# A change to a kernel

A Trainium2 kernel in raw Bass. Each change is traced through the code before it is run; then its result is given, and at the end why.

## The inputs

From the reference program:

~~~python
D_MODEL = 1024
BATCH = 1
SEQ = 256
DEPTH = 2
N_MIXERS = 4
EPS = 1e-6
F32 = jnp.float32
OUT_SCALE = 0.5
A_HEADS = 4
A_DQK = 128
A_DV = 256
A_CHUNK = 64
A_IN = 2 * A_HEADS * A_DQK + 2 * A_HEADS * A_DV + 2 * A_HEADS
B_HEADS = 8
B_DH = 128
B_BLOCK = 256
B_TOPK = 3
B_QBLOCK = 128
ROPE_THETA = 500000.0
ROPE_DIMS = B_DH // 4
B_IN = 3 * B_HEADS * B_DH
C_HEADS = 4
C_DK = D_MODEL // C_HEADS
C_DV = 2 * C_DK
C_CHUNK = 128
C_ROPE_THETA = 10000.0
C_IN = 2 * C_HEADS * C_DK + 2 * C_HEADS * C_DV
D_RNN = D_MODEL
D_BLOCKS = 4
D_BW = D_RNN // D_BLOCKS
D_CONV = 4
LRU_C = 8.0
D_FF = ((8 * D_MODEL // 3 + 255) // 256) * 256
N_LAYERS_A = len(range(0, DEPTH, N_MIXERS))
N_LAYERS_B = len(range(1, DEPTH, N_MIXERS))
N_LAYERS_C = len(range(2, DEPTH, N_MIXERS))
N_LAYERS_D = len(range(3, DEPTH, N_MIXERS))
DEPTH_2 = 1
HEAD_DIM = 64
ROPE_THETA_2 = 10000.0
RMS_EPS = 1e-6
NEG_INF = -1e30
BLOCK = 128
A_Q_HEADS = 8
A_KV_HEADS = 2
A_GROUP = A_Q_HEADS // A_KV_HEADS
def setup_inputs(seed=0):
    out = dict(first_inputs(seed))
    for name, value in second_inputs(seed + 1).items():
        if name != "x":
            out[name + "_2"] = value
    return out
def setup_inputs(seed=0):
    import zlib
    import numpy as np
    out = dict(_drawn_inputs(seed))
    spreads = {}
    factors = {'norm_mix': 3.448,
     'norm_ffn': 3.502,
     'a_g_out': 7.305,
     'b_g_q': 8.0,
     'b_g_k': 8.0,
     'sink_a_2': 8.0,
     'qn_a_2': 21.551,
     'kn_a_2': 8.0,
     'conv_b_2': 25.464,
     'filt_f1_2': 14.333,
     'qn_c_2': 3.26,
     'kn_c_2': 3.014,
     'lam_q1_2': 22.335,
     'lam_q2_2': 17.674,
     'subln_c_2': 20.346,
     'filt_b2_2': 2.686,
     'filt_f2_2': 8.0,
     'hy_d_2': 4.791,
     'lam_k2_2': 3.092,
     'norm2_g_2': 8.0}
    for name, (base, spread) in spreads.items():
        noise = np.random.default_rng([zlib.crc32(name.encode()), seed]).standard_normal(out[name].shape)
        drawn = base * np.exp(spread * noise) if base else spread * noise
        out[name] = jnp.asarray(drawn.astype(out[name].dtype))
    for name, factor in factors.items():
        out[name] = (out[name] * factor).astype(out[name].dtype)
    return out
~~~

## The kernel

This version passes the check below. Parts that the changes do not touch are left out, as marked.

~~~python
from contextlib import ExitStack
import math
import numpy as np
import concourse.bass as bass
from concourse import mybir
F32 = mybir.dt.float32
F32R = mybir.dt.float32r
I32 = mybir.dt.int32
ALU = mybir.AluOpType
ACT = mybir.ActivationFunctionType
AXX = mybir.AxisListType.X
P = 128
S = 256
NT = S // P
DM = 1024
KT = DM // P
EPS = 1e-6
# ... lines 18 to 25 left out
WQ, CH = 8, 4
HD = 64
# ... lines 28 to 30 left out
C2 = float(np.float32(TWO_PI - C1))
C3 = float(np.float32(TWO_PI - C1 - C2))
# ... lines 33 to 39 left out
FFN_UNITS = 4 + 6 * (FB - 1) + 2
# ... lines 41 to 43 left out
U_C = U_F1 + FFN_UNITS
U_GA = U_C + 4 * 8
# ... lines 46 to 55 left out
IN_BLOCKS = ([(U_A + 4 * i, 512, 2 * (i % 2)) for i in range(6)]
             + [(U_B + 4 * i, 512, 2 * (i % 2)) for i in range(6)]
             + [(U_C + 4 * i, C_COLS[i][1], C_BANKS[i]) for i in range(8)]
# ... lines 59 to 67 left out
W_UNITS = (34, 36, 38, 40, 42, 44, 46, 48, 50)
W_STEPS = [U_C + n for n in W_UNITS]
# ... lines 70 to 81 left out
for _name, _n in (("ident", P), ("ones", P), ("sel", AH * P), ("zT", S), ("nrmw", 4), ("inv", BROT // 2), ("maskA", S),
                  ("cosC", NT * HD // 2), ("sinC", NT * HD // 2), ("maskB", 384), ("maskW", NT * S),
# ... lines 84 to 88 left out
def constants():
# ... lines 90 to 112 left out
    invc = (np.float32(10000.0) ** (-np.arange(0, HD, 2, dtype=np.float32) / np.float32(HD))).astype(np.float32)
    angc = (pos[:, None] * invc[None, :]).astype(np.float32).astype(np.float64)
    put("cosC", np.cos(angc).reshape(NT, P, HD // 2).transpose(1, 0, 2))
    put("sinC", np.sin(angc).reshape(NT, P, HD // 2).transpose(1, 0, 2))
# ... lines 117 to 140 left out
for _name, _n in (("bg", 8), ("gq", BD), ("gk", BD), ("qa", HD), ("ka", HD), ("qc", HD), ("kc", HD),
                  ("sink", WQ), ("lq1", HD), ("lk1", HD), ("lq2", HD), ("lk2", HD)):
# ... lines 143 to 145 left out
W_H = 20016
N_WORK = W_H + 2 * 4 * HW
def build(nc, D, out):
    with ExitStack() as ctx:
        def sb(name, shape, dt=F32):
            return ctx.enter_context(nc.sbuf_tensor(name, shape, dt))
        sems = {}
        def sem(name):
            if name not in sems:
                sems[name] = ctx.enter_context(nc.semaphore(name))
            return sems[name]
# ... lines 157 to 177 left out
        rq_a = sb("rq_a", [P, 64])
        rq_t = sb("rq_t", [P, 64])
        sm = sb("sm", [P, 512])
        work_at = -(-nc.sbuf_base // 32) * 32
        work = sb("work", [P, N_WORK])
        obh = nc.alloc_sbuf_tensor_at("obh", [P, 4, S], F32R, offset=work_at + 4 * 4608)
        obl = nc.alloc_sbuf_tensor_at("obl", [P, 4, S], F32R, offset=work_at + 4 * (W_H + 1024))
        ps = [ctx.enter_context(nc.psum_tensor(f"ps{i}", [P, 512], F32)) for i in range(8)]
# ... lines 186 to 240 left out
        C_pd = W(1536, 3072).rearrange("p (t n) -> p t n", t=NT)
# ... lines 242 to 253 left out
        C_L = W(13824, 2048).rearrange("p (b n) -> p b n", b=4)
# ... lines 255 to 257 left out
        C_z = W(17920, 1024)
        h_v = W(18944, 1024).rearrange("p (m t) -> p m t", m=4)
# ... lines 260 to 262 left out
        hid_flat = hid[:, :, :].rearrange("p t n -> p (t n)")
        sil_flat = sil[:, :, :].rearrange("p t n -> p (t n)")
# ... lines 265 to 273 left out
        evac_act, evac_dve = sem("evac_act"), sem("evac_dve")
# ... lines 275 to 278 left out
        def unit_width(u):
            return 256 if U_C + 12 <= u < U_C + 16 else 512
        block = ctx.enter_context(nc.Block())
        @block.sync
        def _(sp):
# ... lines 284 to 330 left out
            rows = [("ffn", D["norm_ffn"].rearrange("l (k p) -> (l k) p", p=P), P),
# ... lines 332 to 334 left out
                    ("subln", D["subln_c_2"], P), ("b1", D["filt_b1_2"], HD), ("f1", D["filt_f1_2"], HD),
                    ("b2", D["filt_b2_2"], HD), ("f2", D["filt_f2_2"], HD),
# ... lines 337 to 349 left out
            for i, (c0, w) in enumerate(C_COLS):
                load_in(U_C + 4 * i, w2, c0, w)
# ... lines 352 to 368 left out
        @block.gpsimd
        def _(pool):
# ... lines 371 to 388 left out
            for d, op in enumerate((ALU.add, ALU.subtract)):
# ... lines 390 to 403 left out
        @block.scalar
        def _(act):
            a_ = nc.scalar.activation
            steps = [0]
            def link(ins):
                steps[0] += 1
                ins.then_inc(sem("act_step"), 1)
                act.wait_ge(sem("act_step"), steps[0])
# ... lines 412 to 421 left out
            def split_hi(slot, loaded, w=512):
                act.wait_ge(raw_loaded[slot], loaded)
                a_(unit_view(whi, slot, w), unit_view(raw, slot, w), ACT.Copy).then_inc(hi_ready, 1)
            def feed(n):
                for u in range(fed[0], n):
                    split_hi(u % RING, 32 * (u // RING + 1), unit_width(u))
                fed[0] = max(fed[0], n)
            def turn_hi(use, scale, pairs=range(4)):
                for p in pairs:
                    act.wait_ge(turned, 4 * use + p + 1)
                    for f in range(2):
                        a_(ath[:, 2 * p + f, :], ps[T_OF[use][p]][:, f * S:(f + 1) * S], ACT.Copy,
# ... lines 434 to 441 left out
            def evac(i, dst, func=ACT.Copy, n=0, tiles=(0,), scale=None):
                u0, w, bk = IN_BLOCKS[i]
                act.wait_ge(unit_used, u0 + 4)
                act.wait_ge(rstd_ready, n + 1)
                for t in tiles:
                    src = ps[bk + t][:, 0:w]
                    if len(dst(t).shape) == 3:
                        src = src.rearrange("p (h n) -> p h n", h=dst(t).shape[1])
                    a_(dst(t), src, func,
                       scale=(rstd if scale is None else scale)[:, n, t:t + 1]).then_inc(evac_act, 1)
            def ffn(n, u0, norm):
# ... lines 453 to 457 left out
                def turn(count, at=0):
                    act.wait_ge(hid_T, count)
                    a_(brh[:, at:at + 2, :], ps[2][:, :].rearrange("p (f t) -> p f t", f=2), ACT.Copy)\
# ... lines 461 to 490 left out
            a_(gcol[:, 0:16], ps[6][:, 0:16], ACT.Copy).then_inc(sem("gcol_ready"), 1)
# ... lines 492 to 501 left out
            evac(0, lambda t: A_qk[:, t, 0:512])
            act.wait_ge(sem("cols_turned"), 2)
            a_(gcol[:, 16:P], ps[7][:, 272:384], ACT.Copy).then_inc(sem("gcol_ready"), 1)
# ... lines 505 to 508 left out
            evac(1, lambda t: A_qk[:, t, 512:1024])
            def copy_qk(dst, n):
                act.wait_ge(sem("a_qk_turned"), n + 1)
                for c in range(2):
                    a_(dst[:, 2 * c:2 * c + 2, :], ps[4 + c][:, :].rearrange("p (h t) -> p h t", h=2), ACT.Copy)\
# ... lines 514 to 516 left out
            link(a_(gate[:, 3, :], gate[:, 2, :], ACT.Exp, scale=-1.0))
# ... lines 518 to 523 left out
            a_(gate[:, 7, :], gate[:, 3, :], ACT.Exp, scale=-1.0).then_inc(sem("g_em"), 1)
# ... lines 525 to 527 left out
            def evac_v(i, b):
                u0, w, bk = IN_BLOCKS[i]
                act.wait_ge(unit_used, u0 + 4)
                a_(v_dst(b)(0), ps[bk][:, :].rearrange("p (h n) -> p h n", h=2), ACT.Copy,
# ... lines 532 to 549 left out
            evac(4, lambda t: A_o[:, t, 0:2, 0:ADV], ACT.Tanh, 0, (0, 1), rhalf)
            filter_squares(2)
            filter_squares(3)
            def a_weights(h):
                act.wait_ge(sem("a_d_ready"), h + 1)
                a_(A_D[:, h % 2, :], A_D[:, h % 2, :], ACT.Exp, scale=-1.0).then_inc(sem("a_e_ready"), 1)
# ... lines 556 to 558 left out
            def odd_copy(i):
# ... lines 560 to 562 left out
                a_(A_odd[:, i % 2, :], ps[2 * (i % 2) + 1][:, :], ACT.Copy).then_inc(sem("odd_copied"), 1)
# ... lines 564 to 572 left out
            evac(5, lambda t: A_o[:, t, 2:4, 0:ADV], ACT.Tanh, 0, (0, 1), rhalf)
# ... lines 574 to 600 left out
            def b_copy(b):
# ... lines 602 to 605 left out
                a_(dst[:, 4 * half:4 * half + 2, :], ps[4 + 2 * (b % 2)][:, :].rearrange("p (h t) -> p h t", h=2),
                   ACT.Copy, scale=gcol[:, g:g + 1]).then_inc(sem("b_copied_act"), 1)
            for b in range(4):
                dst, half = (B_q, b) if b < 2 else (B_k, b - 2)
                feed(U_B + 4 * b + 7 + AHEAD)
                evac(6 + b, lambda t: dst[:, t, half * 512:(half + 1) * 512], n=2)
# ... lines 612 to 615 left out
            a_(sm[:, 126:127], con[:, 0:1], ACT.Exp)
            b_copy(2)
            b_copy(3)
            evac(10, lambda t: B_v[:, t, 0:512], n=2)
# ... lines 620 to 622 left out
            def b_exp(h):
                act.wait_ge(sem("b_max"), h + 1)
                c = sm[:, 64 + 8 * (h % 3):]
                for t, (lo, hi) in enumerate(((0, P), (P, 3 * P))):
                    a_(B_L[:, h % 3, lo:hi], B_L[:, h % 3, lo:hi], ACT.Exp, bias=c[:, t:t + 1],
                       accum_out=c[:, 2 + t:3 + t]).then_inc(sem("b_exp"), 1)
            def b_pt(h):
                act.wait_ge(sem("b_p_turned"), h + 1)
                a_(B_PT[:, h % 2, :], ps[B_TURN[h]][:, 0:384], ACT.Copy).then_inc(sem("b_pt"), 1)
            def b_out(h):
                act.wait_ge(sem("b_pv"), h + 1)
                dst = brh if h < 4 else ath
                a_(dst[:, h, :], ps[B_PV[h]][:, 0:S], ACT.Copy).then_inc(sem("b_out_hi"), 1)
            for i in range(BH + 2):
# ... lines 637 to 641 left out
                if i == 4:
                    evac(11, lambda t: B_v[:, t, 512:1024], n=2)
# ... lines 644 to 647 left out
            stage(5, lambda f: gcol[:, GROWS["n1"] + f:GROWS["n1"] + f + 1], 4, U_C, 6)
            def h_evac(c):
                evac(H_BLOCKS[c], lambda t: C_ph[:, c, t, :], n=4, tiles=(0, 1))
            def h_conv(c):
                dst = h_v if c == 0 else h_x[:, c - 1]
# ... lines 653 to 657 left out
            def h_back(o):
                for t in range(NT):
                    act.wait_ge(sem("h_backed"), NT * o + t + 1)
                    a_(C_vt[:, t, :], ps[(6, 4)[o] + t][:, :], ACT.Copy).then_inc(sem("h_tok"), 1)
            def h_odd(o):
                for kind in range(2):
                    act.wait_ge(sem("h_fwd"), 2 * o + kind + 1)
                    a_(h_o[:, kind, :], ps[5 + 2 * kind][:, :], ACT.Copy).then_inc(sem("h_odd"), 1)
# ... lines 666 to 668 left out
            feed(U_C + 7)
            h_evac(0)
            feed(U_C + 9)
            h_conv(0)
            feed(U_C + 11)
            h_back(0)
            h_evac(1)
            feed(U_C + 12)
            h_odd(0)
            feed(U_C + 15)
# ... lines 679 to 681 left out
            evac(14, lambda t: C_pa[:, t, 0:512], n=4, tiles=(0, 1))
            feed(U_C + 18)
            evac(15, lambda t: C_pa[:, t, 512:768], n=4, tiles=(0, 1))
            act.wait_ge(evac_act, ACT_EVACS[15])
            c_squares([(C_z[:, 0:640], C_pa[:, 0, 0:640]), (hid_flat, C_pa[:, 1, 0:512]),
                       (sil_flat[:, 0:128], C_pa[:, 1, 512:640])])
            feed(U_C + 19)
            h_back(1)
            feed(U_C + 21)
            h_odd(1)
            feed(U_C + 22)
            h_evac(2)
            feed(U_C + 23)
            h_conv(2)
            feed(U_C + 27)
            evac(17, lambda t: C_pd[:, t, 0:512], n=4, tiles=(0, 1))
            feed(U_C + 30)
            a_(sm[:, 126:127], con[:, 0:1], ACT.Exp)
            act.wait_ge(sem("c_w_turned"), 1)
            for c in range(2):
                a_(C_qT[:, 2 * c:2 * c + 2, :], ps[4 + c][:, :].rearrange("p (h t) -> p h t", h=2), ACT.Copy)\
                    .then_inc(sem("c_w_copied"), 1)
            a_(C_kT[:, 0:2, :], ps[6][:, :].rearrange("p (h t) -> p h t", h=2), ACT.Copy).then_inc(sem("c_w_copied"), 1)
            feed(U_C + 32)
            evac(18, lambda t: C_pd[:, t, 512:1024], n=4, tiles=(0, 1))
            def gate_evac(i, half):
                u0, w, bk = IN_BLOCKS[i]
                dst = C_th if i in (22, 23) else C_th2
                act.wait_ge(unit_used, u0 + 4)
                for t in range(NT):
                    a_(dst[:, t, half * 512:(half + 1) * 512], ps[bk + t][:, :], ACT.Tanh,
# ... lines 713 to 721 stand in the diff
                act.wait_ge(sem("w_p_turned"), h + 1)
                a_(C_PT[:, h % 2, :], ps[6 + h % 2][:, :], ACT.Copy).then_inc(sem("w_pt"), 1)
# ... lines 724 to 757 stand in the diff
                    a_((D_qT, D_kT)[c][:, 2 * hh:2 * hh + 2, :],
                       ps[(2, 6)[c] + hh][:, :].rearrange("p (h t) -> p h t", h=2), ACT.Copy).then_inc(sem("d_copied"), 1)
            d_copy(0)
            d_copy(1)
            gate_evac(23, 1)
            feed(U_OA + 4)
            act.wait_ge(sem("lam_dots"), 2)
            a_(sm[:, 202:204], sm[:, 200:202], ACT.Exp).then_inc(sem("lam_exps"), 1)
            def d_exp(h, comps=(0, 1)):
                act.wait_ge(sem("d_max"), h + 1)
                c = sm[:, 208 + 32 * (h % 2):]
                for comp in comps:
                    for t in range(NT):
                        i = 2 * comp + t
                        a_(C_L[:, 2 * (h % 2) + comp, t * S:(t + 1) * S],
                           ps[D_SCORE[h % 2] + comp][:, t * S:(t + 1) * S], ACT.Exp,
                           scale=c[:, 4 + i:5 + i], bias=c[:, 8 + i:9 + i], accum_out=c[:, 12 + i:13 + i])\
                            .then_inc(sem("d_exp"), 1)
            def d_pt(h):
                act.wait_ge(sem("d_p_turned"), h + 1)
                a_(C_PT[:, h % 2, :], ps[6][:, :], ACT.Copy).then_inc(sem("d_pt"), 1)
            def d_out(h):
# ... lines 780 to 783 left out
                a_(C_oc[:, :, h * P:(h + 1) * P], ps[7][:, 0:S].rearrange("p (t n) -> p t n", t=NT),
                   ACT.Copy).then_inc(sem("d_oc"), 1)
            d_exp(0)
            for i in range(CH + 2):
# ... lines 788 to 790 left out
                if i == 2:
                    d_exp(i, (0,))
                    act.wait_ge(sem("merged"), 4)
                    gate_evac(24, 0)
# ... lines 795 to 799 left out
            gate_evac(25, 1)
            feed(U_OC + 3)
            act.wait_ge(sem("sub_ready"), 1)
            for p in range(2):
                act.wait_ge(sem("c_turned"), p + 1)
                a_(brh[:, 2 * p:2 * p + 2, :], ps[6 + p][:, :].rearrange("p (f t) -> p f t", f=2), ACT.Copy,
# ... lines 806 to 812 left out
        @block.vector
        def _(dve):
            v_ = nc.vector
            steps = [0]
            def link(ins):
                steps[0] += 1
                ins.then_inc(sem("dve_step"), 1)
                dve.wait_ge(sem("dve_step"), steps[0])
            fed = [0]
            def split_lo(slot, ready, w=512):
                dve.wait_ge(hi_ready, ready)
                v_.tensor_tensor(unit_view(wlo, slot, w), unit_view(raw, slot, w), unit_view(whi, slot, w),
                                 ALU.subtract).then_inc(lo_ready, 1)
            def feed(n):
                for u in range(fed[0], n):
                    split_lo(u % RING, u + 1, unit_width(u))
                fed[0] = max(fed[0], n)
            def turn_lo(use, scale, pairs=range(4)):
                for p in pairs:
                    dve.wait_ge(turned_hi, 8 * use + 2 * p + 2)
                    for f in range(2):
                        v_.scalar_tensor_tensor(atl[:, 2 * p + f, :], ps[T_OF[use][p]][:, f * S:(f + 1) * S],
                                                scale(2 * p + f), ath[:, 2 * p + f, :], ALU.mult, ALU.subtract)\
                            .then_inc(turned_lo, 1)
            def rsqrt_guess(dst, n):
                a, t = rq_a[:, 0:n], rq_t[:, 0:n]
                link(v_.tensor_scalar(t.bitcast(I32), a.bitcast(I32), 1, None, ALU.logical_shift_right))
                link(v_.tensor_scalar(dst.bitcast(I32), t.bitcast(I32), -1.0, float(0x5F3759DF), ALU.mult, ALU.add))
            def rsqrt_step(dst, n):
                a, t = rq_a[:, 0:n], rq_t[:, 0:n]
                link(v_.tensor_tensor(t, dst, dst, ALU.mult))
                link(v_.scalar_tensor_tensor(t, t, -0.5, a, ALU.mult, ALU.mult))
                link(v_.scalar_tensor_tensor(dst, t, 1.5, dst, ALU.add, ALU.mult))
            def rsqrt(dst, n):
                rsqrt_guess(dst, n)
                for _ in range(3):
                    rsqrt_step(dst, n)
            def row_scale(n):
                dve.wait_ge(ssq_ready, 2 * (n + 1))
                link(v_.tensor_scalar(rq_a[:, 0:NT], ssq[:, n, :], 1.0 / DM, EPS, ALU.mult, ALU.add))
                rsqrt(rstd[:, n, :], NT)
                v_.tensor_scalar(rhalf[:, n, :], rstd[:, n, :], 0.5, None, ALU.mult).then_inc(rstd_ready, 1)
                dve.wait_ge(rstd_ready, n + 1)
            def evac(i, dst, n=0):
                u0, w, bk = IN_BLOCKS[i]
                dve.wait_ge(unit_used, u0 + 4)
                src = ps[bk + 1][:, 0:w]
                if len(dst.shape) == 3:
                    src = src.rearrange("p (h n) -> p h n", h=dst.shape[1])
                v_.tensor_scalar(dst, src, rstd[:, n, 1:2], None, ALU.mult).then_inc(evac_dve, 1)
# ... lines 863 to 876 left out
            def ffn(n, u0, norm):
# ... lines 878 to 882 left out
                def turn(count, at=0):
                    dve.wait_ge(hid_hi, count)
                    v_.tensor_tensor(brl[:, at:at + 2, :], ps[2][:, :].rearrange("p (f t) -> p f t", f=2), brh[:, at:at + 2, :],
                                     ALU.subtract).then_inc(hid_lo, 1)
# ... lines 887 to 903 left out
            def turns(arg, k, cos, red):
                link(v_.tensor_scalar(k, arg, 1.0 / TWO_PI, 0.25 if cos else 0.0, ALU.mult, ALU.add))
                link(v_.tensor_scalar(k, k, MAGIC, MAGIC, ALU.add, ALU.subtract))
# ... lines 907 to 923 left out
            v_.tensor_tensor(wgl[:, :, :], wg[:, :, :], wgh[:, :, :], ALU.subtract).then_inc(sem("wg_split"), 1)
            row_scale(0)
            feed(5 + AHEAD)
            evac(0, A_qk[:, 1, 0:512])
# ... lines 928 to 945 left out
            evac(1, A_qk[:, 1, 512:1024])
# ... lines 947 to 954 left out
            link(v_.scalar_tensor_tensor(gate[:, 1, :], gate[:, 1, :], 0.0, gate[:, 2, :], ALU.min, ALU.subtract))
# ... lines 956 to 958 left out
            link(v_.tensor_tensor(gate[:, 5, :], gate[:, 0, :], gate[:, 4, :], ALU.subtract))
# ... lines 960 to 962 left out
            evac(2, A_v[:, 1, 0:2, 0:ADV])
# ... lines 964 to 974 left out
            evac(3, A_v[:, 1, 2:4, 0:ADV])
# ... lines 976 to 981 left out
            def norm_read(o):
                dve.wait_ge(sem("f_norm"), o + 1)
                v_.tensor_scalar(sm[:, 56 + 4 * o:60 + 4 * o], ps[(4, 0)[o]][:, 0:4], EPS, None, ALU.add)\
# ... lines 985 to 987 left out
            def a_dist(h):
# ... lines 989 to 993 left out
                v_.scalar_tensor_tensor(A_D[:, h % 2, 0:S], mb[:, 0:S], am[:, 0, h:h + 1], maskA,
                                        ALU.subtract, ALU.max).then_inc(sem("a_d0"), 1)
                v_.scalar_tensor_tensor(A_D[:, h % 2, S:384], mb[:, P:S], am[:, 1, h:h + 1], maskA[:, 0:P],
                                        ALU.subtract, ALU.max)\
                    .then_inc(sem("a_d_ready"), 1)
            def a_prob(h):
# ... lines 1000 to 1002 left out
                v_.scalar_tensor_tensor(A_P[:, h % 2, :], ps[6 + h % 2][:, 0:384], float(ADK) ** -0.5, A_D[:, h % 2, :],
# ... lines 1004 to 1012 left out
            def spectrum(i):
# ... lines 1014 to 1017 left out
                if kind == 0:
                    v_.tensor_tensor(H[:, o, 1, :], even, odd, ALU.subtract).then_inc(sem("spec_ready"), 1)
                else:
                    v_.tensor_tensor(H[:, o, 3, :], odd, even, ALU.subtract).then_inc(sem("spec_ready"), 1)
            def norm_sum(p):
# ... lines 1023 to 1031 left out
                link(v_.tensor_tensor(rq_a[:, 0:4], sm[:, 24 + c:28 + c], sm[:, 32 + c:36 + c], ALU.mult))
                link(v_.tensor_scalar(rq_a[:, 0:4], rq_a[:, 0:4], 1.0 / ADV, EPS, ALU.mult, ALU.add))
            def norm_root(p):
                c = 4 * p
                rsqrt(sm[:, 40 + c:44 + c], 4)
# ... lines 1037 to 1044 left out
            def scale_taps():
                c = TAPS["d"]
                link(v_.tensor_copy(rq_a[:, 0:8], sm[:, 56:64]))
                rsqrt(sm[:, 0:8], 8)
# ... lines 1049 to 1053 left out
                v_.tensor_copy(rq_a[:, 0:8], sm[:, 0:8]).then_inc(sem("taps_scaled"), 1)
# ... lines 1055 to 1107 left out
            evac(6, B_q[:, 1, 0:512], n=2)
# ... lines 1109 to 1127 left out
            def b_sums(b):
                kind, half = divmod(b, 2)
                for t in range(NT):
                    dve.wait_ge(sem("b_sq"), 2 * b + t + 1)
                    o = 384 + 16 * kind + 8 * t + 4 * half
                    v_.tensor_reduce(sm[:, o:o + 4], B_sq[:, t, :].rearrange("p (h d) -> p h d", h=4), AXX, ALU.add)\
                        .then_inc(sem("b_ssq"), 1)
                dve.wait_ge(sem("b_ssq"), 2 * b + 2)
                if half == 1:
                    link(v_.tensor_scalar(rq_a[:, 0:16], sm[:, 384 + 16 * kind:400 + 16 * kind], 1.0 / BD, EPS,
                                          ALU.mult, ALU.add))
                    rsqrt(sm[:, 416 + 16 * kind:432 + 16 * kind], 16)
# ... lines 1140 to 1156 left out
            for b in range(1, 4):
                dst, half = (B_q, b) if b < 2 else (B_k, b - 2)
                feed(U_B + 4 * b + 7 + AHEAD)
                evac(6 + b, dst[:, 1, half * 512:(half + 1) * 512], n=2)
# ... lines 1161 to 1164 left out
                if b == 1:
                    link(v_.tensor_scalar(sm[:, 416:432], sm[:, 416:432], float(BD) ** -0.5, None, ALU.mult))
# ... lines 1167 to 1171 left out
            evac(10, B_v[:, 1, 0:512], n=2)
# ... lines 1173 to 1176 left out
            def b_logits(h):
# ... lines 1178 to 1186 left out
                for t, (lo, hi) in enumerate(((0, P), (P, 3 * P))):
                    ins = v_.tensor_reduce(c[:, 4 + t:5 + t], B_L[:, h % 3, lo:hi], AXX, ALU.max)
# ... lines 1189 to 1197 left out
            def b_out(h):
                dve.wait_ge(sem("b_out_hi"), h + 1)
                hi, lo = (brh, brl) if h < 4 else (ath, atl)
                v_.tensor_tensor(lo[:, h, :], ps[B_PV[h]][:, 0:S], hi[:, h, :], ALU.subtract).then_inc(sem("b_out_lo"), 1)
            for i in range(BH + 2):
# ... lines 1203 to 1207 left out
                if i == 4:
                    evac(11, B_v[:, 1, 512:1024], n=2)
# ... lines 1210 to 1213 left out
            stage(5, lambda f: gcol[:, GROWS["n1"] + f:GROWS["n1"] + f + 1], 4, U_C, 4, ahead=6)
            hh = HD // 2
            for kind, name in enumerate(("qa", "ka", "qc", "kc")):
# ... lines 1217 to 1219 left out
                v_.tensor_tensor(C_T1[:, kind, :, hh:HD], cosC, g(hh, HD), ALU.mult)
                v_.scalar_tensor_tensor(C_T2[:, kind, :, 0:hh], sinC, -1.0, g(hh, HD), ALU.mult, ALU.mult)
                ins = v_.tensor_tensor(C_T2[:, kind, :, hh:HD], sinC, g(0, hh), ALU.mult)
            ins.then_inc(sem("c_tables"), 1)
            dve.wait_ge(sem("c_tables"), 1)
            def c_sums(i, src, o, nh):
                dve.wait_ge(sem("c_sq"), i + 1)
                v_.tensor_reduce(sm[:, o:o + nh], src.rearrange("p (h d) -> p h d", h=nh), AXX, ALU.add)\
                    .then_inc(sem("c_ssq"), 1)
            def c_norms(pieces, o, n):
                dve.wait_ge(sem("c_ssq"), pieces)
                link(v_.tensor_scalar(rq_a[:, 0:n], sm[:, o:o + n], 1.0 / HD, EPS, ALU.mult, ALU.add))
                rsqrt(sm[:, o:o + n], n)
# ... lines 1233 to 1236 left out
            def c_rotate(t, c0, nh, kind, after):
                y = C_pa[:, t, c0:c0 + nh * HD].rearrange("p (h d) -> p h d", h=nh)
                z = C_z[:, 0:nh * HD].rearrange("p (h d) -> p h d", h=nh)
                for lo in (0, hh):
                    ins = v_.tensor_tensor(z[:, :, lo:lo + hh], y[:, :, hh - lo:HD - lo],
                                           C_T2[:, kind, t, lo:lo + hh].unsqueeze(1).to_broadcast([P, nh, hh]), ALU.mult)
                link(ins)
                link(v_.tensor_tensor(y, y, C_T1[:, kind, t, :].unsqueeze(1).to_broadcast([P, nh, HD]), ALU.mult))
                tick()
                return v_.tensor_tensor(y, y, z, ALU.add)
            def c_scale(t, c0, nh, o, dst=None):
                y = C_pa[:, t, c0:c0 + nh * HD].rearrange("p (h d) -> p h d", h=nh)
                return v_.tensor_tensor(y if dst is None else dst, y, sm[:, o:o + nh].unsqueeze(2).to_broadcast([P, nh, HD]), ALU.mult)
            def h_taps(c):
                dst = h_v if c == 0 else h_x[:, c - 1]
# ... lines 1252 to 1262 left out
            def spectral(o):
                for kind in range(2):
# ... lines 1265 to 1267 left out
                    if kind == 0:
                        v_.tensor_tensor(h_u[:, 1, :], even, odd, ALU.subtract).then_inc(sem("h_folded"), 1)
                    else:
                        v_.tensor_tensor(h_u[:, 3, :], odd, even, ALU.subtract).then_inc(sem("h_folded"), 1)
# ... lines 1272 to 1278 left out
            def spectral_end(o):
                dve.wait_ge(sem("h_prod"), 6 * o + 4)
                v_.tensor_tensor(h_w[:, 0:2, :], h_w[:, 0:2, :], h_w[:, 2:4, :], ALU.subtract).then_inc(sem("h_parts"), 1)
# ... lines 1282 to 1284 left out
                v_.tensor_tensor(h_w[:, 3, :], h_w[:, 0, :], h_w[:, 1, :], ALU.subtract).then_inc(sem("h_y"), 1)
                v_.tensor_tensor(h_u[:, 2, :], h_u[:, 0, :], h_u[:, 1, :], ALU.subtract).then_inc(sem("h_prod"), 1)
                v_.tensor_tensor(h_u[:, 3, :], h_u[:, 0, :], h_u[:, 1, :], ALU.add).then_inc(sem("h_y"), 1)
            def hyena_gate(o):
                for m in range(4):
                    dve.wait_ge(sem("h_bwd"), 2 * o + m // 2 + 1)
                    dve.wait_ge(sem("h_tap"), 8 * (o + 2))
                    v = h_v[:, m, :].rearrange("p (j q) -> p q j", q=2)
# ... lines 1293 to 1295 left out
                for b in range(2):
                    dve.wait_ge(sem("h_sum"), 4 * o + 2 * b + 2)
                    v = h_v[:, 2 * b:2 * b + 2, :]
                    v_.tensor_tensor(v, v, h_x[:, o, 2 * b:2 * b + 2, :], ALU.mult).then_inc(sem("h_z"), 1)
            feed(U_C + 8)
            h_taps(0)
            feed(U_C + 11)
            spectral(0)
            feed(U_C + 12)
            spectral_imag(0)
            feed(U_C + 13)
            spectral_end(0)
            feed(U_C + 15)
            h_taps(1)
            feed(U_C + 16)
            hyena_gate(0)
            feed(U_C + 18)
            c_sums(0, C_z[:, 0:640], 300, 10)
            c_sums(1, hid_flat, 310, 8)
            c_sums(2, sil_flat[:, 0:128], 318, 2)
            c_norms(3, 300, 20)
            limit[0] = U_C + 19
            link(c_rotate(0, 0, 8, 0, None))
            feed(U_C + 20)
            spectral(1)
            feed(U_C + 22)
            spectral_imag(1)
            feed(U_C + 24)
            spectral_end(1)
            feed(U_C + 25)
            h_taps(2)
            feed(U_C + 26)
            limit[0] = U_C + 30
            for t in range(NT):
                if t:
                    link(c_rotate(t, 0, 8, 0, None))
                    tick()
                link(c_rotate(t, 512, 2, 1, None))
                for twin in range(2):
                    kd = C_kd[:, t, :].rearrange("p (h w d) -> p h w d", h=2, w=2)[:, :, twin, :]
                    link(c_scale(t, 512, 2, 308 + 10 * t, kd))
                tick()
            v_.tensor_scalar(sm[:, 300:320], sm[:, 300:320], float(HD) ** -0.5, None, ALU.mult)\
                .then_inc(sem("c_w_ready"), 1)
            dve.wait_ge(sem("c_w_ready"), 1)
            feed(U_C + 30)
            hyena_gate(1)
# ... lines 1343 to 1366 stand in the diff
                z = C_z.rearrange("p (k h d) -> p k h d", k=2, h=8)
                return y, z
            def d_sines(t):
                y, z = d_halves(t)
                for kind in range(2):
                    for lo in (0, HD // 2):
                        hi = lo + HD // 2
                        ins = v_.tensor_tensor(z[:, kind, :, lo:hi], y[:, kind, :, HD // 2 - lo:HD - lo],
                                               C_T2[:, 2 + kind, t, lo:hi].unsqueeze(1).to_broadcast([P, 8, HD // 2]),
                                               ALU.mult)
                link(ins)
            def d_cosines(t):
                y, z = d_halves(t)
                for kind in range(2):
                    ins = v_.tensor_tensor(y[:, kind], y[:, kind],
                                           C_T1[:, 2 + kind, t, :].unsqueeze(1).to_broadcast([P, 8, HD]), ALU.mult)
                link(ins)
            def d_add(t):
                link(v_.tensor_tensor(C_pd[:, t, 0:1024], C_pd[:, t, 0:1024], C_z, ALU.add))
            def d_scale_keys():
                for t in range(NT):
                    y, z = d_halves(t)
                    o = 328 + 16 * t
                    v_.tensor_tensor(y[:, 1], y[:, 1], sm[:, o:o + 8].unsqueeze(2).to_broadcast([P, 8, HD]), ALU.mult)\
                        .then_inc(sem("c_d_ready"), 1)
            def w_out(i):
# ... lines 1393 to 1438 stand in the diff
                dve.wait_ge(evac_act, ACT_EVACS[21 + 2 * b])
                for nb in halves:
                    if b == 2 and nb == 0:
                        dve.wait_ge(half_used, 5)
                    else:
                        dve.wait_ge(unit_used, u_last)
                    for t in tiles:
                        th = gate[:, t, nb * 512:(nb + 1) * 512]
                        m = C_mg[:, t, nb * 512:(nb + 1) * 512]
                        bk = ps[banks[2 * nb + t]][:, :]
                        if b == 0:
                            v_.scalar_tensor_tensor(m, th, 1.0, bk, ALU.add, ALU.mult).then_inc(sem("merged"), 1)
                        else:
                            link(v_.scalar_tensor_tensor(th, th, 1.0, bk, ALU.add, ALU.mult))
                            v_.tensor_tensor(m, m, th, ALU.add).then_inc(sem("merged"), 1)
            for i, (a, b) in enumerate((("lq1", "lk1"), ("lq2", "lk2"))):
                link(v_.tensor_tensor(rq_a[:, 0:64], R(a), R(b), ALU.mult))
                v_.tensor_reduce(sm[:, 200 + i:201 + i], rq_a[:, 0:64], AXX, ALU.add).then_inc(sem("lam_dots"), 1)
                dve.wait_ge(sem("lam_dots"), i + 1)
            dve.wait_ge(sem("lam_exps"), 1)
            link(v_.tensor_tensor(sm[:, 204:205], sm[:, 203:204], sm[:, 202:203], ALU.subtract))
            link(v_.tensor_scalar(sm[:, 205:206], sm[:, 204:205], LAM0, None, ALU.subtract))
# ... lines 1461 to 1463 left out
            def d_max(h):
# ... lines 1465 to 1468 left out
                for comp in range(2):
                    link(v_.tensor_reduce(c[:, 2 * comp:2 * comp + 2],
                                          ps[D_SCORE[h % 2] + comp][:, :].rearrange("p (t s) -> p t s", t=NT), AXX, ALU.max))
# ... lines 1472 to 1475 left out
            def d_prob(h):
# ... lines 1477 to 1480 left out
                for t in range(NT):
                    e0 = C_L[:, 2 * (h % 2), t * S:(t + 1) * S]
                    e1 = C_L[:, 2 * (h % 2) + 1, t * S:(t + 1) * S]
                    link(v_.tensor_scalar(e0, e0, c[:, 16 + t:17 + t], None, ALU.mult))
                    v_.scalar_tensor_tensor(e0, e1, c[:, 18 + t:19 + t], e0, ALU.mult, ALU.add).then_inc(sem("d_p"), 1)
            def d_norms(p):
# ... lines 1487 to 1489 left out
                link(v_.tensor_scalar(rq_a[:, 0:4], sm[:, 272 + c:276 + c], 1.0 / (2 * HD), EPS, ALU.mult, ALU.add))
                rsqrt(sm[:, 284 + c:288 + c], 4)
# ... lines 1492 to 1510 left out
            for p in range(2):
                dve.wait_ge(sem("c_hi"), p + 1)
                v_.scalar_tensor_tensor(brl[:, 2 * p:2 * p + 2, :], ps[6 + p][:, :].rearrange("p (f t) -> p f t", f=2),
                                        sm[:, 280:281], brh[:, 2 * p:2 * p + 2, :], ALU.mult, ALU.subtract)\
# ... lines 1515 to 1530 left out
        @block.tensor
        def _(pe):
# ... lines 1533 to 1596 left out
            def units(i, lo=0, hi=4, use=None, beside=None):
                u0, w, bk = IN_BLOCKS[i]
                if lo == 0:
                    back = BACK[i]
                    if back >= 0:
                        pe.wait_ge(evac_act, ACT_EVACS[back])
                        pe.wait_ge(evac_dve, DVE_EVACS[back])
                for c in range(lo, hi):
                    up_unit((u0 + c) % RING, c, bk, w, u0 + c + 1, None if use is None else 8 * use + 2 * (c + 1),
                            beside=beside)
# ... lines 1607 to 1940 left out
            def h_back(o):
                pe.wait_ge(*((sem("h_tap"), 8) if o == 0 else (sem("h_z"), 2)))
                for t in range(NT):
                    for m in range(4):
                        ins = nc.tensor.transpose(ps[(6, 4)[o] + t][:, m * P:(m + 1) * P], h_v[:, m, :].rearrange("p (j q) -> p q j", q=2)[:, t, :], ident)
# ... lines 1946 to 2015 left out
            def p_turn(h, p_sem, pt_sem, out_sem, src):
                pe.wait_ge(sem(p_sem), 2 * h + 2)
                if h >= 2:
                    pe.wait_ge(sem(pt_sem), h - 1)
                for s in range(2):
                    for t in range(NT):
                        ins = nc.tensor.transpose(ps[6 + h % 2][:, s * S + t * P:s * S + (t + 1) * P],
                                                  src[:, t * S + s * P:t * S + (s + 1) * P], ident)
                ins.then_inc(sem(out_sem), 1)
            def w_pv(i):
                pe.wait_ge(sem("w_pt"), 2 * i + 2)
                if i >= 2:
                    pe.wait_ge(sem("w_out_lo"), i - 1)
                if i == 0:
                    pe.wait_ge(evac_act, ACT_EVACS[18])
                g = i // 2
                for s in range(2):
                    for f in range(2):
                        rows = slice(64 * f, 64 * f + 64)
                        ins = mm(ps[2 + i % 2][rows, 0:S], C_pa[:, s, 640 + g * HD:640 + (g + 1) * HD],
# ... lines 2036 to 2063 stand in the diff
                    pe.wait_ge(sem("w_out_lo"), 4)
                    pe.wait_ge(sem("w_pt"), WQ)
                for h in range(CH):
                    for t in range(NT):
                        c0 = 512 * c + h * P
                        ins = nc.tensor.transpose(ps[(2, 6)[c] + h // 2][:, (h % 2) * S + t * P:(h % 2) * S + (t + 1) * P],
                                                  C_pd[:, t, c0:c0 + P], ident)
                ins.then_inc(sem("d_turned"), 1)
            d_turn(0)
            d_turn(1)
            units(23, 3, 4)
            def d_scores(h):
                if h == 0:
                    pe.wait_ge(sem("d_copied"), 4)
                elif h == 1:
                    pe.wait_ge(sem("merged"), 4)
                else:
                    pe.wait_ge(sem("d_exp"), 4 * (h - 1))
                for comp in range(2):
                    rows = slice(64 * comp, 64 * comp + 64)
# ... lines 2084 to 2087 left out
            def d_p_turn(h):
# ... lines 2089 to 2093 left out
                for s in range(2):
                    for t in range(NT):
                        ins = nc.tensor.transpose(ps[6][:, s * S + t * P:s * S + (t + 1) * P],
                                                  C_L[:, 2 * (h % 2), t * S + s * P:t * S + (s + 1) * P], ident)
                ins.then_inc(sem("d_p_turned"), 1)
            def d_pv(h):
# ... lines 2100 to 2102 left out
                for t in range(NT):
                    for s in range(2):
                        ins = mm(ps[7][:, t * P:(t + 1) * P], C_PT[:, h % 2, s * S + t * P:s * S + (t + 1) * P],
                                 C_pd[:, s, 1024 + h * P:1024 + (h + 1) * P], start=(s == 0), stop=(s == 1))
# ... lines 2107 to 2109 left out
            for h in range(CH + 1):
# ... lines 2111 to 2117 left out
                if h == CH:
                    pe.wait_ge(sem("h_lo"), 1)
                    pe.wait_ge(sem("d_exp"), 4 * CH)
                    down_unit(U_OB % RING, 0, True, False, U_OB + 1, obh, obl, OB_BANKS)
                if h >= 1:
                    d_pv(h - 1)
            for p in range(2):
                k = p + 1
                down_unit((U_OB + k) % RING, k, False, False, U_OB + k + 1, obh, obl, OB_BANKS)
# ... lines 2127 to 2132 left out
            down_unit((U_OB + 3) % RING, 3, False, True, U_OB + 4, obh, obl, OB_BANKS)
# ... lines 2134 to 2174 left out
~~~

## The check

Each version is built for the chip and then run in the instruction-level simulator with its race detector on. The run must end, and the outputs must be finite and agree with the reference within bounds. A version can fail by a data race, a semaphore race, a deadlock, NaN or inf, wrong values, a read of memory that it has not written, or a refusal by the build. The simulator fills memory that was never written with NaN and refuses most reads of bytes that still belong to an earlier tile.

## Change 1, to the kernel above

~~~diff
--- before.py
+++ after.py
@@ -713,9 +713,9 @@
                        scale=rhalf[:, 4, t:t + 1]).then_inc(evac_act, 1)
             def w_exp(h):
                 act.wait_ge(sem("w_max"), h + 1)
-                c = sm[:, 128 + 16 * (h % 2):]
+                c = sm[:, 128 + 16 * (h % 4):]
                 for t in range(NT):
-                    a_(C_L[:, h % 2, t * S:(t + 1) * S], C_L[:, h % 2, t * S:(t + 1) * S], ACT.Exp,
+                    a_(C_L[:, h % 4, t * S:(t + 1) * S], C_L[:, h % 4, t * S:(t + 1) * S], ACT.Exp,
                        bias=c[:, 2 + t:3 + t], accum_out=c[:, 4 + t:5 + t]).then_inc(sem("w_exp"), 1)
                 a_(c[:, 6:8], c[:, 2:4], ACT.Exp, bias=R("sink")[:, h:h + 1]).then_inc(sem("w_exp"), 1)
             def w_pt(h):
@@ -724,34 +724,30 @@
             def w_out(i):
                 act.wait_ge(sem("w_pv"), i + 1)
                 a_(brh[:, i, :], ps[2 + i % 2][:, 0:S], ACT.Copy).then_inc(sem("w_out_hi"), 1)
-            for i in range(WQ + 2):
-                if i == 1:
-                    evac(19, lambda t: C_pd[:, t, 1024:1536], n=4, tiles=(0, 1))
-                if i == 3:
-                    gate_evac(20, 0)
-                if i == 5:
-                    gate_evac(21, 1)
-                if i == 7:
-                    gate_evac(22, 0)
+            w_exp(0)
+            feed(W_STEPS[0])
+            w_exp(1)
+            evac(19, lambda t: C_pd[:, t, 1024:1536], n=4, tiles=(0, 1))
+            w_pt(0)
+            act.wait_ge(sem("h_z"), 4)
+            a_(obh[:, :, :], h_v, ACT.Copy).then_inc(sem("h_hi"), 1)
+            for i in range(WQ // 2):
+                feed(W_STEPS[2 * i + 1])
+                if i < 3:
+                    w_exp(2 * i + 2)
                 if i == 0:
-                    w_exp(0)
-                if i < WQ:
-                    feed(W_STEPS[i])
-                if 0 < i < WQ:
-                    w_exp(i)
-                if i == 0:
-                    act.wait_ge(sem("h_z"), 4)
-                    a_(obh[:, :, :], h_v, ACT.Copy).then_inc(sem("h_hi"), 1)
-                if 0 <= i - 1 < WQ:
-                    w_pt(i - 1)
-                if i == WQ:
-                    feed(W_STEPS[WQ])
-                if i == 1:
                     act.wait_ge(evac_act, ACT_EVACS[18])
                     c_squares([(C_z, C_pd[:, 0, 0:1024]), (hid_flat, C_pd[:, 1, 0:512]),
                                (sil_flat, C_pd[:, 1, 512:1024])])
-                if i >= 3 and i % 2 == 1:
-                    w_out((i - 3) // 2)
+                w_pt(2 * i + 1)
+                if i < 3:
+                    feed(W_STEPS[2 * i + 2])
+                    w_exp(2 * i + 3)
+                    gate_evac(20 + i, (0, 1, 0)[i])
+                    w_pt(2 * i + 2)
+                    w_out(i)
+            feed(W_STEPS[WQ])
+            w_out(3)
             def d_copy(c):
                 act.wait_ge(sem("d_turned"), c + 1)
                 for hh in range(2):
@@ -1343,24 +1339,24 @@
             feed(U_C + 31)
             def w_logits(h):
                 dve.wait_ge(sem("w_scores"), h + 1)
-                if h >= 2:
-                    dve.wait_ge(sem("w_p_turned"), h - 1)
-                c = sm[:, 128 + 16 * (h % 2):]
+                if h >= 4:
+                    dve.wait_ge(sem("w_p_turned"), h - 3)
+                c = sm[:, 128 + 16 * (h % 4):]
                 for t in range(NT):
-                    v_.scalar_tensor_tensor(C_L[:, h % 2, t * S:(t + 1) * S], ps[4 + h % 2][:, t * S:(t + 1) * S],
+                    v_.scalar_tensor_tensor(C_L[:, h % 4, t * S:(t + 1) * S], ps[4 + h % 2][:, t * S:(t + 1) * S],
                                             sm[:, 300 + 10 * t + h:301 + 10 * t + h], maskW[:, t, :],
                                             ALU.mult, ALU.add).then_inc(sem("w_l"), 1)
                 dve.wait_ge(sem("w_l"), 2 * h + 2)
-                link(v_.tensor_reduce(c[:, 0:2], C_L[:, h % 2, :].rearrange("p (t s) -> p t s", t=NT), AXX, ALU.max))
+                link(v_.tensor_reduce(c[:, 0:2], C_L[:, h % 4, :].rearrange("p (t s) -> p t s", t=NT), AXX, ALU.max))
                 v_.tensor_scalar(c[:, 2:4], c[:, 0:2], R("sink")[:, h:h + 1], -1.0, ALU.max, ALU.mult)\
                     .then_inc(sem("w_max"), 1)
             def w_prob(h):
                 dve.wait_ge(sem("w_exp"), 3 * h + 3)
-                c = sm[:, 128 + 16 * (h % 2):]
+                c = sm[:, 128 + 16 * (h % 4):]
                 link(v_.tensor_tensor(c[:, 8:10], c[:, 4:6], c[:, 6:8], ALU.add))
                 link(v_.reciprocal(c[:, 10:12], c[:, 8:10]))
                 for t in range(NT):
-                    v_.tensor_scalar(C_L[:, h % 2, t * S:(t + 1) * S], C_L[:, h % 2, t * S:(t + 1) * S],
+                    v_.tensor_scalar(C_L[:, h % 4, t * S:(t + 1) * S], C_L[:, h % 4, t * S:(t + 1) * S],
                                      c[:, 10 + t:11 + t], None, ALU.mult).then_inc(sem("w_p"), 1)
             def d_halves(t):
                 y = C_pd[:, t, 0:1024].rearrange("p (k h d) -> p k h d", k=2, h=8)
@@ -1393,46 +1389,52 @@
                 dve.wait_ge(sem("w_out_hi"), i + 1)
                 v_.tensor_tensor(brl[:, i, :], ps[2 + i % 2][:, 0:S], brh[:, i, :], ALU.subtract)\
                     .then_inc(sem("w_out_lo"), 1)
-            for i in range(WQ + 2):
-                if 1 <= i - 1 < WQ:
-                    w_prob(i - 1)
-                if i < WQ:
-                    w_logits(i)
-                if i == 0:
-                    feed(U_C + 32)
-                    w_prob(0)
-                if i == 5:
-                    d_sines(0)
-                if i == 6:
-                    d_cosines(0)
-                if i == 7:
-                    d_add(0)
-                    d_sines(1)
-                if i == 8:
-                    d_cosines(1)
-                    d_add(1)
-                    d_scale_keys()
-                if i < WQ:
-                    feed(W_STEPS[i])
-                if i >= 3 and i % 2 == 1:
-                    w_out((i - 3) // 2)
-                if i == 1:
-                    dve.wait_ge(sem("h_hi"), 1)
-                    v_.tensor_tensor(obl[:, :, :], h_v, obh[:, :, :], ALU.subtract).then_inc(sem("h_lo"), 1)
-                if i == 2:
-                    c_sums(3, C_z, 320, 16)
-                if i == 3:
-                    c_sums(4, hid_flat, 336, 8)
-                    c_sums(5, sil_flat, 344, 8)
-                if i == 4:
-                    dve.wait_ge(sem("c_ssq"), 6)
-                    link(v_.tensor_scalar(rq_a[:, 0:32], sm[:, 320:352], 1.0 / HD, EPS, ALU.mult, ALU.add))
-                    rsqrt_guess(sm[:, 320:352], 32)
-                if 4 <= i < 7:
-                    rsqrt_step(sm[:, 320:352], 32)
-                if i == 6:
-                    q_scale = sm[:, 320:352].rearrange("p (t h) -> p t h", t=NT)[:, :, 0:8]
-                    link(v_.tensor_scalar(q_scale, q_scale, float(HD) ** -0.5, None, ALU.mult))
+            w_logits(0)
+            feed(U_C + 32)
+            w_prob(0)
+            w_logits(1)
+            feed(W_STEPS[0])
+            w_prob(1)
+            w_logits(2)
+            feed(W_STEPS[1])
+            w_logits(3)
+            dve.wait_ge(sem("h_hi"), 1)
+            v_.tensor_tensor(obl[:, :, :], h_v, obh[:, :, :], ALU.subtract).then_inc(sem("h_lo"), 1)
+            w_prob(2)
+            feed(W_STEPS[2])
+            c_sums(3, C_z, 320, 16)
+            w_prob(3)
+            w_logits(4)
+            feed(W_STEPS[3])
+            w_out(0)
+            w_logits(5)
+            c_sums(4, hid_flat, 336, 8)
+            c_sums(5, sil_flat, 344, 8)
+            w_prob(4)
+            feed(W_STEPS[4])
+            dve.wait_ge(sem("c_ssq"), 6)
+            link(v_.tensor_scalar(rq_a[:, 0:32], sm[:, 320:352], 1.0 / HD, EPS, ALU.mult, ALU.add))
+            rsqrt(sm[:, 320:352], 32)
+            w_prob(5)
+            w_logits(6)
+            feed(W_STEPS[5])
+            w_out(1)
+            w_logits(7)
+            d_sines(0)
+            w_prob(6)
+            feed(W_STEPS[6])
+            q_scale = sm[:, 320:352].rearrange("p (t h) -> p t h", t=NT)[:, :, 0:8]
+            link(v_.tensor_scalar(q_scale, q_scale, float(HD) ** -0.5, None, ALU.mult))
+            w_prob(7)
+            d_cosines(0)
+            d_add(0)
+            d_sines(1)
+            w_out(2)
+            d_cosines(1)
+            d_add(1)
+            d_scale_keys()
+            w_out(3)
+            feed(W_STEPS[7])
             feed(U_OA + 4)
             def merge(b, banks, u_last, halves=(0, 1), tiles=range(NT)):
                 gate = (C_th2, C_th, C_th2)[b]
@@ -2036,28 +2038,27 @@
                                  C_PT[:, f, s * S:(s + 1) * S], start=(s == 0), stop=(s == 1))
                 ins.then_inc(sem("w_pv"), 1)
             def w_turn(h):
-                p_turn(h, "w_p", "w_pt", "w_p_turned", C_L[:, h % 2, :])
+                p_turn(h, "w_p", "w_pt", "w_p_turned", C_L[:, h % 4, :])
             w_scores(0)
             units(19, 2, 4)
             w_turn(0)
-            units(20, 0, 1)
             w_scores(1)
-            units(20, 1, 2)
+            units(20, 0, 2)
             w_turn(1)
             for i, block in enumerate((20, 21, 22)):
-                units(block, 2, 3)
-                w_pv(i)
-                units(block, 3, 4)
+                units(block, 2, 4)
                 w_turn(2 * i + 2)
-                units(block + 1, 0, 1)
                 if i < 2:
                     w_scores(i + 2)
+                w_pv(i)
                 if i < 2:
-                    units(block + 1, 1, 2)
+                    units(block + 1, 0, 2)
                     w_turn(2 * i + 3)
+            units(23, 0, 1)
             w_turn(7)
-            units(23, 1, 3)
+            units(23, 1, 2)
             w_pv(3)
+            units(23, 2, 3)
             def d_turn(c):
                 if c == 0:
                     pe.wait_ge(sem("c_d_ready"), NT)
~~~

### Trace

1. The diff, hunk by hunk.
   - ACT `w_exp`: `c` and `C_L` move from `h % 2` to `h % 4`.
   - ACT loop: rewritten as straight code plus four trips. `evac(19)`, `gate_evac(20..22)`, `c_squares`, `w_pt` and `w_out` are reordered.
   - DVE `w_logits`, `w_prob`: slots become `h % 4`. The reuse wait becomes `w_p_turned` >= h-3 for h >= 4.
   - DVE loop: unrolled. The three `rsqrt_step` calls become one `rsqrt`.
   - PE `w_turn`: source slot becomes `h % 4`.
   - PE order: `w_turn(2i+2)` and `w_scores(i+2)` now stand before `w_pv(i)`. Units are regrouped.

2. Bounds of the wider slots. `C_L` is `W(13824, 2048)` with b=4, so each slot has 512 columns and slots 0..3 exist. The statistics start at `sm` columns 128, 144, 160 and 176 and use 12 columns each, ending at 188. The printed neighbours are column 126 below and the lambda values at 200 and above. Does an earlier hyena buffer alias slots 2 and 3 of `C_L`? The lines declaring `h_u`, `h_w` and `h_x` are left out, so that place stays undecided.

3. Reuse of a `C_L` slot. `w_logits(4)` rewrites slot 0, last read by `w_turn(0)`. It waits for `w_p_turned` >= 1, which that turn's last transpose raises. `w_logits(7)` waits for 4, which `w_turn(3)` raises, and slot 3 was head 3's. The statistics of head h-4 were last read in `w_prob(h-4)`, which `w_turn(h-4)` needs through `w_p` >= 2(h-4)+2. This distance is covered.

4. Ring progress and possible cycles. `W_STEPS[0]` is U_C+34 and covers units 32 and 33, used by `units(20, 0, 2)`. Both engines feed to 36 before heads 2 and 3 need later units. At ACT trip 0: `feed` to 36, `w_exp(2)`, squares, `w_pt(1)`, `feed` to 38, `w_exp(3)`, `gate_evac(20, 0)`, `w_pt(2)`, `w_out(0)`.
   On PE: `units(20, 2, 4)`, `w_turn(2)`, `w_scores(2)`, `w_pv(0)`. `w_turn(2)` needs `w_p` >= 6 from `w_prob(2)`, and DVE reaches that once `w_exp(2)` is done. DVE's wait on `h_hi` is met after `w_pt(0)`. At trip 1 both engines feed to 40 before units 38 and 39 are used. No cycle appears in the printed waits, although the loader's own waits are left out.

5. The probability transposes. `p_turn(h)` writes `ps[6 + h % 2]` and for h >= 2 waits for `w_pt` >= h-1. For h=2 this is 1, so ACT's copy from bank 6 for head 0 is finished. For h=7 it is 6, so head 5's copy from bank 7 is finished. The PSUM side holds.

6. The SBUF copy `C_PT` is the remaining buffer in that chain. ACT writes `C_PT[:, h % 2, :]` after one wait, `act.wait_ge(sem("w_p_turned"), h + 1)`. `w_pv(i)` reads `C_PT[:, f, ...]` for f=0 and 1, meaning heads 2i and 2i+1. `C_PT` keeps two slots; the change widens `C_L`, not `C_PT`. What keeps head 2 from replacing head 0 before `w_pv(0)` reads it?

7. In the starting version PE issued `w_pv(i)`, then `units(block, 3, 4)`, then `w_turn(2i+2)`. The Trainium skill's TensorE page states that MATMULs start and complete in program order. Thus `w_p_turned` reaching 2i+3 also meant that `w_pv(i)` had finished, and `w_pt(2i+2)` was safe without naming `w_pv`.

8. In the changed version, trip i=0: `w_turn(2)` raises `w_p_turned` to 3. After that PE still has `w_scores(2)` and then `w_pv(0)`. ACT's `w_pt(2)` waits for exactly 3, then writes slot 0. `w_pv(0)` waits for `w_pt` >= 2, already given by heads 0 and 1, and reads slot 0 for head 0. The value 2 does not order it against the third write.

9. Could another ACT wait before `w_pt(2)` carry the missing order? `w_exp(3)` waits for `w_max` >= 4, which goes back to the scores of heads 2 and 3, produced by `w_scores(1)`. The four `w_scores` calls serve eight heads, so each covers a pair. `gate_evac(20, 0)` waits for `unit_used` at block 20's fourth unit, issued by `units(20, 2, 4)` before `w_turn(2)`. `feed(W_STEPS[1])` and `feed(W_STEPS[2])` wait for loaded raw units up to 37, and the loads' release conditions precede block 20's end at most. `w_out(0)`, which waits for `w_pv` >= 1, stands after `w_pt(2)`, so it comes too late.

10. Could PE's waits order the read first? Those waits hold PE back, and so only delay `w_pv(0)`. `w_scores(2)` stands between signal and read, and it lengthens the exposed window. No printed edge runs from `w_pv(0)` to `w_pt(2)`.

11. A middle trip, i=1: `w_turn(4)` raises the count to 5, ACT's `w_pt(4)` writes slot 0, and `w_pv(1)` still has to read slot 0 for head 2. The last trip, i=2, does the same with `w_pt(6)` and `w_pv(2)`, with no `w_scores` between. The odd slot is different: `w_turn(2i+3)` follows `w_pv(i)`, so `w_pt(2i+3)` is ordered.

12. Remaining places. `rsqrt` is the guess followed by three steps, the same arithmetic as before. The query scale is applied before `d_scale_keys` and the later c_w uses are already done. `d_sines(0)` overwrites `C_z` after `c_sums(3)`, on the same engine with linked steps between. `w_out(i)` on DVE waits for `w_out_hi` >= i+1, and `w_pv(2)` waits for `w_out_lo` >= 1 before reusing bank 2.

13. Weighing. The unordered write and read of `C_PT[:, 0, :]` exist in all three trips on every schedule, since no semaphore joins them. Head 2's data could also replace head 0's and give wrong values, but the race detector meets the unordered pair first. Hidden aliasing under slots 2 and 3, if unordered, would also be a race. The forecast is a data race between ACT's `w_pt(2)` and TensorE's `w_pv(0)`.

Verdict before the run: it fails with a data race (chance of passing: 4 in 100).

### Result

The version failed with a data race.

~~~text
RaceCondition: Single-core race (core 0)
WRITE(work) without proper synchronization with prior op READ(work) which is PE instruction #3302, but this WRITE is only synchronized with PE instructions through #3297.
Prior Instruction I-6638 :  PE Matmult wait:S[evac_act]>=28 out=[dt.float32@ps2_set:[[512, 64], [1, 256]]] in=[dt.float32@work_set+15872:[[24112, 128], [1, 256]], dt.float32@work_set+640:[[24112, 128], [1, 64]]] start_tensor_calc=True stop_tensor_calc=False tile_size=(128, 64) tile_position=(0, 0) 
Current Instruction I-1574 : ACT Activation wait:S[w_p_turned]>=3 out=[dt.float32@work_set+15872:[[24112, 128], [1, 512]]] in=[dt.float32@ps6_set:[[512, 128], [1, 512]], 0, 1, 0] func=ActivationFunctionType.Copy  update:S[w_pt]++1
~~~

## Trying a fix

Steps 6 to 8 found this fault. The prior read, PE #3302, is `w_pv(0)`'s first matmul on `C_PT` slot 0 (`work_set+15872`); the write is `w_pt(2)`, waiting `w_p_turned` >= 3, which orders PE only through #3297. `w_pt` needs a wait on `w_pv`; that keeps the new PE order.

~~~diff
--- before.py
+++ after.py
@@ -721,4 +721,6 @@
             def w_pt(h):
                 act.wait_ge(sem("w_p_turned"), h + 1)
+                if h >= 2:
+                    act.wait_ge(sem("w_pv"), h // 2)
                 a_(C_PT[:, h % 2, :], ps[6 + h % 2][:, :], ACT.Copy).then_inc(sem("w_pt"), 1)
             def w_out(i):
~~~

Head h reuses the slot that `w_pv(h // 2 - 1)` reads, and `w_pv` reaches h // 2 on that call's last matmul, so all three trips are ordered. The new risk is a deadlock: `w_pv(i)` needs `w_pt` >= 2i+2 and, at i=2, `w_out_lo` >= 1, both met by ACT work before `w_pt(2i+2)`. The left-out waits of `w_scores`, and aliasing under the wider `C_L`, remain the main doubts. Chance of passing: 83 in 100.

The patched version passed the check.

The run confirms that the wait on `w_pv` closes the race and that no deadlock follows; the patched version was not run on a chip. The patch cures the fault. At heads 2, 4 and 6 the copy now has to follow `w_pv`, as the two slots of `C_PT` require; at heads 3, 5 and 7 the wait repeats TensorE's order. The forecast's "both met by ACT work" is wrong for `w_out_lo`: VectorE's `w_out(0)` raises it, after ACT's `w_out(0)`.

## Why change 1 failed

A semaphore covers a read only if its increment comes after that read. Before the change `w_pv(i)` preceded `w_turn(2i+2)`, and by the Trainium skill's TensorE page matmuls complete in program order, so the turn's count covered it.

A chip is exposed too: the skill's architecture page calls unsynchronised access to the same memory by parallel engines a real hazard. Head 2's probabilities could replace head 0's; not run.

The trace in hindsight. Steps 6 to 8 decided it, step 11 extended it to the other trips, and the message confirms the pair of step 13. Only the i=0 pair is reported; the i=1 and i=2 pairs were not seen to fail, and the patched version orders them by the same wait.

Step 2 left the aliasing of `C_L` slots 2 and 3 open, and step 4 the loader's waits. The patched version keeps the `h % 4` slots and the VectorE and TensorE orders, so the simulator found neither a race nor a deadlock there. Step 9's bound on the loads' release conditions rested on left-out lines; the order that the message finds missing agrees with it.

To carry over. When a consumer is moved behind the next producer's signal on an in-order engine, check every buffer whose reuse relied on that signal implying the consumer had finished, here the two-slot `C_PT`, which was not widened with `C_L`.
